# A change to a kernel

A Trainium2 kernel in Tile for eight cores. Each change is traced through the code before it is run; then its result is given, and at the end why.

## The inputs

From the reference program:

~~~python
D_MODEL = 1024
BATCH = 1
SEQ = 1024
DEPTH = 1
DEC_BATCH = 1
DEC_SEQ = 256
PAST_LEN = 128
GRID_W = 64
N_HEADS = 8
HEAD_DIM = 64
ATTN_WIDTH = N_HEADS * HEAD_DIM
CONV_WIDTH = D_MODEL - ATTN_WIDTH
WIN_H_MAX = 8
WIN_W = 16
Q_COL_BLOCK = 16
K_COL_BLOCK = Q_COL_BLOCK + WIN_W
D_FF = 2816
PROJ_WIDTH = 3 * ATTN_WIDTH + 3 * CONV_WIDTH + 2 * D_MODEL
DEEPNORM_ALPHA = (2 * DEPTH) ** 0.25
DEEPNORM_BETA = (8 * DEPTH) ** -0.25
LN_EPS = 1e-5
kernel_name = 'hybrid_natten_shortconv_deepnorm_encoder'
_first_inputs = setup_float32
_narrow_inputs = setup_float32
~~~

The reference program's inputs, by name, type and shape, before any split over the cores:

~~~text
x_prompt: bfloat16 [1, 1024, 1024]
x_sample: bfloat16 [1, 256, 1024]
w_in: bfloat16 [1, 1024, 5120]
b_in: bfloat16 [1, 5120]
attn_rpb: bfloat16 [1, 8, 15, 31]
sc_conv_w: bfloat16 [1, 3, 512]
sc_conv_b: bfloat16 [1, 512]
w_br_attn: bfloat16 [1, 512, 1024]
w_br_conv: bfloat16 [1, 512, 1024]
w_o: bfloat16 [1, 1024, 1024]
b_o: bfloat16 [1, 1024]
ln1_g: bfloat16 [1, 1024]
ln1_b: bfloat16 [1, 1024]
ffn_w_up: bfloat16 [1, 1024, 5632]
ffn_b_up: bfloat16 [1, 5632]
ffn_conv_w: bfloat16 [1, 3, 5632]
ffn_conv_b: bfloat16 [1, 5632]
ffn_w_down: bfloat16 [1, 2816, 1024]
ffn_b_down: bfloat16 [1, 1024]
ln2_g: bfloat16 [1, 1024]
ln2_b: bfloat16 [1, 1024]
~~~

## The kernel

This version passes the check below.

~~~python
import numpy as np
import concourse.bass as bass
from concourse import mybir
from concourse.masks import make_identity
BF = mybir.dt.bfloat16
F32 = mybir.dt.float32
OP = mybir.AluOpType
ACT = mybir.ActivationFunctionType
ALPHA = 2.0 ** 0.25
EPS = 1e-5
AXES = ("core_a", "core_b", "hbm")
NEG = -1e30
EARLY = 5
def input_shard_spec():
    return {
        "x_prompt": (None, AXES, None),
        "x_sample": (None, AXES, None),
        "attn_rpb": (None, AXES, None, None),
        "sc_conv_w": (None, None, AXES),
        "sc_conv_b": (None, AXES),
    }
def kernel(tc, ins, outs):
    nc = tc.nc
    pid = nc.partition_id()
    D = 1024
    KD = 8
    FF = 2816
    HT = 164
    xp = ins["x_prompt"][0]
    xs = ins["x_sample"][0]
    w_in = ins["w_in"][0]
    b_in = ins["b_in"][0]
    w_up = ins["ffn_w_up"][0]
    w_dn = ins["ffn_w_down"][0]
    qj = np.arange(64)
    js = np.clip(qj - 8, 0, 48)
    valid = (qj[None, :] >= js[:, None]) & (qj[None, :] < js[:, None] + 16)
    mask_np = np.where(valid, 0.0, NEG).astype(np.float32)
    mask_c = nc.inline_tensor(np.concatenate([mask_np, mask_np], 0), "attn_mask")
    pp = np.arange(128)
    tok_c = nc.inline_tensor(np.concatenate(
        [np.where(pp[:, None] % t == pp[None, :] % t, t / 128.0, 0.0) for t in (64, 32)], 1).astype(np.float32),
        "token_mean")
    edge_np = np.ones((8, 4), np.float32)
    edge_np[0, 0] = edge_np[0, 2] = 0.0
    edge_np[7, 1] = edge_np[7, 3] = 0.0
    edge_c = nc.inline_tensor(edge_np, "edge_mask")
    rpb_pad = nc.dram_tensor("rpb_pad", [64, 640], BF)
    from contextlib import ExitStack
    with ExitStack() as es:
        es.enter_context(tc.manual_schedule())
        P1 = es.enter_context(tc.sbuf_pool(name="p1", bufs=1))
        PE = es.enter_context(tc.sbuf_pool(name="pe", bufs=1))
        PW = es.enter_context(tc.sbuf_pool(name="pw", bufs=11))
        PR = es.enter_context(tc.sbuf_pool(name="pr", bufs=2))
        PH = es.enter_context(tc.sbuf_pool(name="ph", bufs=3))
        PS = es.enter_context(tc.psum_pool(name="ps", bufs=5))
        PT = es.enter_context(tc.psum_pool(name="pt", bufs=3))
        cursor = {"early": 0, "mid": 0, "late": 0}
        def shared(when, shape, dt, name):
            size = int(np.prod(shape[1:])) * (4 if dt == F32 else 2)
            off = cursor[when]
            cursor[when] = off + (size + 127) // 128 * 128
            return PE.tile(shape, dt, name=name, offset=off)
        def mm_bank():
            return PS.tile([128, 512], F32, name="mmb")
        def tr_bank(shape, dt):
            return PT.tile(shape, dt, name="trb")
        ident = P1.tile([128, 128], BF, name="ident")
        make_identity(nc, ident[:])
        ones = P1.tile([128, 128], BF, name="ones")
        nc.vector.memset(ones[:], 1.0 / D)
        half = P1.tile([128, 1], F32, name="half")
        nc.vector.memset(half[:], -0.5)
        ones_f = P1.tile([128, 1], F32, name="ones_f")
        nc.vector.memset(ones_f[:], 1.0)
        q = nc.gpsimd
        def wslot(shape):
            return PW.tile(shape, BF, name="wslot")
        xpn = shared("early", [128, D], BF, "xpn")
        xsn = shared("early", [32, D], BF, "xsn")
        nc.sync.dma_start(out=xpn[:], in_=xp)
        nc.sync.dma_start(out=xsn[:], in_=xs)
        rp = shared("early", [1, 640], BF, "rp")
        nc.vector.memset(rp[:], 0.0)
        rows = [shared("early", [128, 128], BF, f"rows{i}") for i in range(4)]
        for r in rows[::-1]:
            nc.vector.memset(r[:], 0.0)
        rA = shared("early", [128, 10, KD, 64], BF, "rA")
        rB = shared("early", [128, 10, KD, 64], BF, "rB")
        rS = shared("early", [128, 10, KD, 32], BF, "rS")
        nc.vector.memset(rA[:, 9], 0.0)
        nc.vector.memset(rB[:, 0], 0.0)
        nc.vector.memset(rS[:, 0:10:9], 0.0)
        wq = shared("early", [128, KD, 3, 2, 64], BF, "wq")
        w_in_k = w_in.rearrange("(k p) c -> p k c", p=128)
        for i in range(3):
            for h in range(2):
                nc.sync.dma_start(out=wq[:, :, i, h, :],
                                  in_=w_in_k[:, :, bass.ds(pid * 64 + (3 * h + i) * 512, 64)])
        Ts = shared("early", [128, 16, 64], BF, "Ts")
        Tn = shared("early", [128, 8, 64], BF, "Tn")
        q.dma_start(out=rp[:, 64:529], in_=ins["attn_rpb"][0, 0].rearrange("d c -> (d c)").unsqueeze(0))
        dummy = P1.tile([128, 4], F32, name="dummy")
        nc.scalar.activation(dummy[:, 0:1], half[:], ACT.Exp)
        junk = P1.tile([128, 512], BF, name="junk")
        nc.vector.memset(junk[:], 0.0)
        def warm(n):
            pb = mm_bank()
            for _ in range(n):
                nc.tensor.matmul(pb[:], lhsT=junk[:, 0:128], rhs=junk[:], start=True, stop=True)
        sxA = P1.tile([128, KD, 64], BF, name="sxA")
        sxB = P1.tile([128, KD, 64], BF, name="sxB")
        sxS = P1.tile([128, KD, 32], BF, name="sxS")
        xo = P1.tile([128, KD, HT], BF, name="xo")
        maskt = shared("early", [128, 64], F32, "maskt")
        pieces = [(rA[:, 1:9], sxA), (rB[:, 1:9], sxB), (rS[:, 1:9], sxS)]
        with tc.collective(replica_groups=[list(range(8))], shared_outs=[p_[0] for p_ in pieces], sems=3) as cc:
            for h in range(2):
                q.dma_start(out=rows[3][0:6, 64 * h:64 * h + 64],
                            in_=b_in[0:3072].rearrange("(g c) -> g c", g=6)[:, bass.ds(pid * 64, 64)])
            q.dma_start(out=rows[3][6:9, 64:128], in_=ins["sc_conv_w"][0])
            q.dma_start(out=rows[3][9:10, 64:128], in_=ins["sc_conv_b"][:, :])
            warm(3)
            tb = tr_bank([128, KD, 128], BF)
            for k in range(KD):
                nc.tensor.transpose(tb[:, k, :], xpn[:, k * 128:(k + 1) * 128], ident[:])
            nc.vector.tensor_copy(sxA[:], tb[:, :, 0:64])
            nc.vector.tensor_copy(sxB[:], tb[:, :, 64:128])
            tbs = tr_bank([128, KD, 32], BF)
            for k in range(KD):
                nc.tensor.transpose(tbs[:, k, :], xsn[:, k * 128:(k + 1) * 128], ident[0:32, 0:32])
            nc.vector.tensor_copy(sxS[:], tbs[:])
            incs = [cc.remote_dma_broadcast_einops(d, s_[:], remote_sem=sem, repeat="R p k t -> S p R k t")
                    for (d, s_), sem in zip(pieces, cc.sems)]
            for (d, s_), sem, inc in zip(pieces, cc.sems, incs):
                cc.wait_inc(sem, inc, acquire=[d])
        q.dma_start(out=rpb_pad[:, :], in_=rp[:].unsqueeze(1).to_broadcast([1, 64, 640]))
        nc.vector.tensor_copy(xo[:, :, 1:65], sxA[:])
        nc.vector.tensor_copy(xo[:, :, 65:129], sxB[:])
        nc.vector.tensor_copy(xo[:, :, 131:163], sxS[:])
        cw = ins["ffn_conv_w"][0]
        def rowload(tile, r0, n, src):
            q.dma_start(out=tile[r0:r0 + n, :], in_=src.rearrange("(n c) -> n c", c=128))
        rowload(rows[0], 88, 16, b_in[3072:5120])
        rowload(rows[0], 104, 8, ins["b_o"][0])
        rowload(rows[0], 112, 8, ins["ln1_g"][0])
        rowload(rows[0], 120, 8, ins["ln1_b"][0])
        rowload(rows[0], 0, 44, ins["ffn_b_up"][0])
        rowload(rows[0], 44, 44, cw[0])
        skew = bass.AP(rpb_pad, 79, [[639, 64], [31, 15], [1, 64]])
        q.dma_start(out=Ts[0:64, 0:15, :], in_=skew)
        q.dma_start(out=Ts[64:128, 1:16, :], in_=skew)
        q.dma_start(out=maskt[:], in_=mask_c[:, :])
        rowload(rows[1], 0, 44, cw[1])
        rowload(rows[1], 44, 44, cw[2])
        rowload(rows[2], 0, 44, ins["ffn_conv_b"][0])
        rowload(rows[2], 44, 8, ins["ffn_b_down"][0])
        def after_arrival(dma):
            tc.add_manual_dep(dma.ins, arrived.ins.name, mybir.DependencyInfo(
                mybir.DependencyClass.Sync, mybir.DependencyReason.DATA), reason="the all-gather goes first")
        pv = nc.vector.partition_id()
        arrived = nc.vector.tensor_copy(
            xo[:, :, 129:130], rA[:, bass.ds(pv + 2, 1), :, 0:1].rearrange("p r k t -> p (r k) t"))
        edge = P1.tile([128, 4], F32, name="edge")
        smalls = [(edge[:], edge_c[bass.ds(pid, 1), :].to_broadcast([128, 4]))]
        tok = P1.tile([128, 256], F32, name="tok")
        smalls.append((tok[:], tok_c[:, :]))
        g2 = [P1.tile([128, n], BF, name=f"g2{n}") for n in (512, 256)]
        b2 = [P1.tile([128, n], BF, name=f"b2{n}") for n in (512, 256)]
        for ts, src in ((g2, ins["ln2_g"][:, :]), (b2, ins["ln2_b"][:, :])):
            for t, n in zip(ts, (512, 256)):
                tk = n // 8
                for j in range(D // n):
                    smalls.append((t[tk * j:tk * j + tk, :], src[:, n * j:n * j + n].to_broadcast([tk, n])))
        def small():
            if smalls:
                o_, i_ = smalls.pop(0)
                nc.sync.dma_start(out=o_, in_=i_)
        wg = []
        for s in range(4):
            w = wslot([128, KD, 512])
            dma = nc.sync.dma_start(out=w[:], in_=w_in_k[:, :, 3072 + s * 512:3072 + (s + 1) * 512])
            if s == 0:
                after_arrival(dma)
            wg.append(w)
        wbr = []
        wba = ins["w_br_attn"][0].rearrange("(r p) c -> p r c", p=64)
        wbc = ins["w_br_conv"][0].rearrange("(r p) c -> p r c", p=64)
        for s in range(2):
            w = wslot([128, 8, 512])
            nc.sync.dma_start(out=w[0:64], in_=wba[:, :, s * 512:(s + 1) * 512])
            nc.sync.dma_start(out=w[64:128], in_=wbc[:, :, s * 512:(s + 1) * 512])
            small()
            wbr.append(w)
        wo = []
        w_o_k = ins["w_o"][0].rearrange("(k p) c -> p k c", p=128)
        for s in range(2):
            w = wslot([128, KD, 512])
            nc.sync.dma_start(out=w[:], in_=w_o_k[:, :, s * 512:(s + 1) * 512])
            small()
            wo.append(w)
        wu = []
        w_up_k = w_up.rearrange("(k p) c -> p k c", p=128)
        wd = []
        w_dn_k = w_dn.rearrange("(k p) c -> p k c", p=128)
        def load_up(ss, after=None):
            for s in ss:
                w = wslot([128, KD, 512])
                for h in range(2):
                    dma = nc.sync.dma_start(out=w[:, :, 256 * h:256 * h + 256],
                                            in_=w_up_k[:, :, FF * h + s * 256:FF * h + (s + 1) * 256])
                    if after is not None:
                        tc.add_manual_dep(dma.ins, after.ins.name, mybir.DependencyInfo(
                            mybir.DependencyClass.Sync, mybir.DependencyReason.DATA), reason="the all-to-all goes first")
                        after = None
                small()
                wu.append(w)
        def load_down():
            for s in range(6):
                n = 4 if s < 5 else 2
                w = wslot([128, 4, D])
                nc.sync.dma_start(out=w[:, 0:n, :], in_=w_dn_k[:, 4 * s:4 * s + n, :])
                wd.append(w)
        load_up(range(EARLY))
        warm(18)
        cols = P1.tile([128, 512], F32, name="cols")
        def columns(i):
            tb = tr_bank([128, 128], BF)
            nc.tensor.transpose(tb[:], rows[i][:], ident[:])
            nc.vector.tensor_copy(cols[:, i * 128:(i + 1) * 128], tb[:])
        columns(3)
        c_bup, c_w0, c_bg, c_bo, c_g1, c_b1 = 0, 44, 88, 104, 112, 120
        c_w1, c_w2, c_qkv, c_sc = 128, 172, 384, 390
        c_cb, c_bd = 256, 300
        def col(c):
            return cols[:, c:c + 1]
        qb = P1.tile([128, 4], F32, name="qb")
        nc.vector.memset(qb[0:64, 3:4], 0.125)
        nc.vector.memset(qb[64:128, 3:4], 1.0)
        nc.vector.tensor_scalar(qb[0:64, 0:1], cols[0:64, c_qkv:c_qkv + 1], 0.125, None, OP.mult)
        nc.vector.tensor_copy(qb[0:64, 1:3], cols[0:64, c_qkv + 1:c_qkv + 3])
        nc.vector.tensor_copy(qb[64:128, 0:3], cols[64:128, c_qkv + 3:c_qkv + 6])
        NT = 1280
        qkv = [shared("early", [128, NT], BF, f"qkv{i}") for i in range(3)]
        z = shared("early", [128, 1284], BF, "z")
        za = shared("mid", [128, 1284], BF, "za")
        for c0 in (0, 1025, 1026, 1283):
            nc.gpsimd.memset(z[64:128, c0:c0 + 1], 0.0)
        def part(ap, c):
            if c == 2:
                return ap[:, 1024:1280].rearrange("p (r t) -> p r t", t=32)
            return ap[:, 0:1024].rearrange("p (r h t) -> p r h t", h=2, t=64)[:, :, c, :]
        for c in range(3):
            src = (rA, rB, rS)[c]
            n = 512 if c < 2 else 256
            for i in range(3):
                pb = mm_bank()
                for k in range(KD):
                    nc.tensor.matmul(pb[:, 0:n], lhsT=wq[:, k, i].rearrange("p h c -> p (h c)"),
                                     rhs=src[:, 1:9, k, :], start=k == 0, stop=k == KD - 1)
                dst = part(qkv[i], c)
                sp = pb[:, 0:n].rearrange("p (r t) -> p r t", r=8)
                if i == 0:
                    nc.scalar.activation(dst, sp, ACT.Identity, bias=qb[:, 0:1], scale=qb[:, 3:4])
                elif i == 1:
                    nc.vector.tensor_scalar(dst, sp, qb[:, 1:2], None, OP.add)
                else:
                    nc.scalar.activation(dst, sp, ACT.Identity, bias=qb[:, 2:3])
            if c == 0:
                for h, n0 in ((0, 0), (1, 1)):
                    hp = slice(64 * h, 64 * h + 64)
                    mk = maskt[hp].unsqueeze(1)
                    nc.vector.tensor_tensor(Ts[hp, n0:n0 + 15], Ts[hp, n0:n0 + 15], mk.to_broadcast([64, 15, 64]), OP.add)
                    nc.vector.memset(Ts[hp, 15 * (1 - h)], 0.0)
                    nc.vector.tensor_copy(Tn[hp], Ts[hp, 3 + n0:11 + n0])
            if c == 1:
                nc.vector.tensor_copy(xo[:, :, 0:1], rB[:, bass.ds(pv, 1), :, 63:64].rearrange("p r k t -> p (r k) t"))
            if c == 2:
                nc.vector.tensor_copy(xo[:, :, 130:131], rS[:, bass.ds(pv, 1), :, 31:32].rearrange("p r k t -> p (r k) t"))
                nc.vector.tensor_copy(xo[:, :, 163:164], rS[:, bass.ds(pv + 2, 1), :, 0:1].rearrange("p r k t -> p (r k) t"))
            if c == 1:
                nc.vector.tensor_tensor(z[64:128, 1:1025], qkv[0][64:128, 0:1024], qkv[2][64:128, 0:1024], OP.mult)
        nc.vector.tensor_tensor(z[64:128, 1027:1283], qkv[0][64:128, 1024:1280], qkv[2][64:128, 1024:1280], OP.mult)
        qT, kT, vT = (t[0:64] for t in qkv)
        gbT = qkv[1][64:128]
        send = P1.tile([128, 8, HT], BF, name="send")
        recv = P1.tile([128, 8, HT], BF, name="recv")
        a2a = ExitStack()
        cc = a2a.enter_context(tc.collective(replica_groups=[list(range(8))], shared_outs=[recv[:]], sems=1))
        nc.gpsimd.memset(send[:, 0, 0:1], 0.0)
        nc.gpsimd.memset(send[:, 7, 129:130], 0.0)
        nc.gpsimd.memset(send[:, 0, 130:131], 0.0)
        nc.gpsimd.memset(send[:, 7, 163:164], 0.0)
        cs = lambda i: cols[64:128, c_sc + i:c_sc + i + 1]
        zb, ze = z[64:128], za[64:128, 1:1283]
        gp_ = nc.gpsimd
        gp_.tensor_scalar(ze, zb[:, 1:1283], cs(1), cs(3), OP.mult, OP.add)
        zt = shared("early", [128, 1284], BF, "zt")[64:128, 1:1283]
        for tap in (0, 2):
            gp_.tensor_scalar(zt, zb[:, tap:tap + 1282], cs(tap), None, OP.mult)
            gp_.tensor_tensor(ze, ze, zt, OP.add)
        gp_.tensor_tensor(send[64:128, :, 1:129], za[64:128, 1:1025].rearrange("p (s t) -> p s t", t=128),
                          gbT[:, 0:1024].rearrange("p (s t) -> p s t", t=128), OP.mult)
        gp_.tensor_tensor(send[64:128, :, 131:163], za[64:128, 1027:1283].rearrange("p (s t) -> p s t", t=32),
                          gbT[:, 1024:1280].rearrange("p (s t) -> p s t", t=32), OP.mult)
        def halos(eng, p0):
            s = send[p0:p0 + 64]
            eng.tensor_copy(s[:, 0:7, 129:130], s[:, 1:8, 1:2])
            eng.tensor_copy(s[:, 1:8, 0:1], s[:, 0:7, 128:129])
            eng.tensor_copy(s[:, 0:7, 163:164], s[:, 1:8, 131:132])
            eng.tensor_copy(s[:, 1:8, 130:131], s[:, 0:7, 162:163])
        halos(gp_, 64)
        st = P1.tile([128, 40], F32, name="st")
        gh = P1.tile([128, 16], F32, name="gh")
        tg = P1.tile([128, 16, HT], F32, name="tg")
        gates = iter(range(16))
        def gate():
            m = next(gates, None)
            if m is None:
                return
            pb = mm_bank()
            w = wg[m // 4]
            for k in range(KD):
                nc.tensor.matmul(pb[:, 0:HT], lhsT=w[:, k, (m % 4) * 128:(m % 4) * 128 + 128],
                                 rhs=xo[:, k, :], start=k == 0, stop=k == KD - 1)
            nc.scalar.activation(tg[:, m, :], pb[:, 0:HT], ACT.Tanh, bias=gh[:, m:m + 1], scale=0.5)
        Vn = shared("early", [128, 17, 64], BF, "Vn")
        groups = [(0, [128 * j for j in range(8)]), (8, [128 * j + 64 for j in range(7)]),
                  (15, [1024, 1152])]
        def v_group(base, offs):
            tb = tr_bank([128, 8, 64], BF)
            for j, o in enumerate(offs):
                nc.tensor.transpose(tb[:, j, :], vT[:, o:o + 128], ident[0:64, 0:64])
            nc.vector.tensor_copy(Vn[:, base:base + len(offs), :], tb[:, 0:len(offs), :])
        blocks = [(r, r + 1, True) for r in range(0, 16, 2)] + [(r, r + 1, False) for r in range(0, 4, 2)]
        state = {}
        def scores(n):
            i0, i1, prompt = blocks[n]
            nk = 512 if prompt else 256
            win = [min(max(i - 4, 0), 8) if prompt else 0 for i in (i0, i1)]
            tb0 = 0 if prompt else 1024
            bases = [w - i + 7 for w, i in zip(win, (i0, i1))]
            if bases[0] == bases[1]:
                assert bases[0] == 3
                table = Tn[:, 0:nk // 64, :]
            else:
                table = Ts[:, bases[0]:bases[0] + nk // 64, :]
            sb = mm_bank()
            for h, i in enumerate((i0, i1)):
                k0 = tb0 + 64 * win[h]
                nc.tensor.matmul(sb[64 * h:64 * h + 64, 0:nk], lhsT=qT[:, tb0 + 64 * i:tb0 + 64 * i + 64],
                                 rhs=kT[:, k0:k0 + nk], start=True, stop=True)
            s1 = PR.tile([128, 512], F32, name="s1")
            nm = st[:, 4 * n:4 * n + 1]
            nc.vector.tensor_tensor_reduce(s1[:, 0:nk], sb[:, 0:nk], table.rearrange("p a b -> p (a b)"),
                                           -1.0, 3e38, OP.add, OP.min, nm)
            pr = PR.tile([128, 512], BF, name="pr")
            sm = st[:, 4 * n + 1:4 * n + 2]
            nc.scalar.activation(pr[:, 0:nk], s1[:, 0:nk], ACT.Exp, bias=nm, scale=-1.0, accum_out=sm)
            state[n] = (win, nk, pr, sm)
        def normed(n):
            win, nk, pr, sm = state[n]
            rs = st[:, 4 * n + 2:4 * n + 3]
            nc.vector.reciprocal(rs, sm)
            pn = PR.tile([128, 512], BF, name="pn")
            nc.vector.tensor_scalar(pn[:, 0:nk], pr[:, 0:nk], rs, None, OP.mult)
            state[n] = (win, nk, pn)
        def turned(n):
            win, nk, pn = state[n]
            tb = tr_bank([128, 4, 128], BF)
            nch = nk // 128
            for c in range(nch):
                nc.tensor.transpose(tb[:, c, :], pn[:, c * 128:(c + 1) * 128], ident[:])
            pT = PR.tile([128, 4, 128], BF, name="pT")
            nc.vector.tensor_copy(pT[:, 0:nch, :], tb[:, 0:nch, :])
            state[n] = (win, nch, pT)
        def values(n):
            win, nch, pT = state.pop(n)
            i0, i1, prompt = blocks[n]
            yb = tr_bank([64, 128], F32)
            for h in range(2):
                for c in range(nch):
                    if not prompt:
                        vi = 15 + c
                    elif win[h] % 2 == 0:
                        vi = win[h] // 2 + c
                    else:
                        vi = 8 + (win[h] - 1) // 2 + c
                    nc.tensor.matmul(yb[:, 64 * h:64 * h + 64], lhsT=Vn[:, vi, :],
                                     rhs=pT[:, c, 64 * h:64 * h + 64], start=c == 0, stop=c == nch - 1)
            if prompt:
                nc.scalar.copy(send[0:64, i0 // 2, 1:129], yb[:])
            else:
                s0 = 4 * (i0 // 2)
                nc.scalar.copy(send[0:64, s0:s0 + 4, 131:163], yb[:].rearrange("p (s t) -> p s t", t=32))
        nb = len(blocks)
        for i in range(nb + 3):
            if i < nb:
                scores(i)
            if 1 <= i <= nb:
                normed(i - 1)
            if i < 3:
                v_group(*groups[i])
            if 1 <= i < 4:
                columns(i - 1)
            if i == 1:
                nc.vector.tensor_scalar(gh[:], cols[:, c_bg:c_bg + 16], 0.5, None, OP.mult)
            if i >= 1:
                gate()
            if 2 <= i < nb + 2:
                turned(i - 2)
            if i >= 3:
                values(i - 3)
        halos(nc.vector, 0)
        (rsem,) = cc.sems
        inc = cc.remote_dma_broadcast_einops(recv[:], send[:], remote_sem=rsem, rearrange="R p S t -> S p R t")
        cc.wait_inc(rsem, inc, acquire=[recv[:]])
        a2a.close()
        for _ in range(16):
            gate()
        xa = shared("late", [128, KD, HT], F32, "xa")
        for k in range(KD):
            nc.gpsimd.tensor_scalar(xa[:, k, :], xo[:, k, :], ALPHA, col(c_bo + k), OP.mult, OP.add)
        bup = cols[:, c_bup:c_bup + 44]
        w0 = cols[:, c_w0:c_w0 + 44]
        w2 = cols[:, c_w2:c_w2 + 44]
        vmin = shared("late", [128, HT], F32, "vmin")
        b1m = shared("late", [128, HT], BF, "b1m")
        cbias = shared("late", [128, 3, 44], F32, "cbias")
        ed = shared("late", [128, 44, 4], F32, "ed")
        ag = P1.tile([128, 16], F32, name="ag")
        em = P1.tile([128, 4], F32, name="em")
        def conv_constants():
            gp_.tensor_tensor(cbias[:, 0, :], bup, w0, OP.mult)
            gp_.tensor_tensor(cbias[:, 1, :], bup, w2, OP.mult)
            gp_.tensor_tensor(cbias[:, 2, :], bup, cols[:, c_w1:c_w1 + 44], OP.mult)
            gp_.tensor_tensor(cbias[:, 2, :], cbias[:, 2, :], cols[:, c_cb:c_cb + 44], OP.add)
            for i in range(2):
                gp_.tensor_tensor(cbias[:, 2, :], cbias[:, 2, :], cbias[:, i, :], OP.add)
            gp_.tensor_scalar(em[:], edge[:], -1.0, 1.0, OP.mult, OP.add)
            gp_.memset(vmin[:], EPS)
            gp_.memset(b1m[:], 1.0)
            for c0, st_, e0 in ((0, 163, 0), (129, 1, 1)):
                e1 = slice(e0, 4 if e0 == 0 else 3, 3 if e0 == 0 else 1)
                cc_ = slice(c0, c0 + st_ + 1, st_)
                gp_.tensor_scalar(vmin[:, cc_], em[:, e1], 1e36, EPS, OP.mult, OP.add)
                gp_.tensor_copy(b1m[:, cc_], edge[:, e1])
            gp_.tensor_scalar(b1m[:], b1m[:], col(c_b1), None, OP.mult)
            for i, side in ((0, 0), (1, 1), (2, 0), (3, 1)):
                gp_.tensor_scalar(ed[:, :, i], cbias[:, side, :], em[:, i:i + 1], None, OP.mult)
            gp_.tensor_scalar(ag[:, 0:8], cols[:, c_g1:c_g1 + 8], ALPHA, None, OP.mult)
            gp_.tensor_scalar(ag[:, 8:16], cols[:, c_b1:c_b1 + 8], ALPHA, None, OP.mult)
            gp_.tensor_tensor(ag[:, 8:16], ag[:, 8:16], cols[:, c_bd:c_bd + 8], OP.add)
        conv_constants()
        mT = shared("late", [128, KD, HT], BF, "mT")
        for m in range(8):
            pa = mm_bank()
            pc = mm_bank()
            w = wbr[m // 4]
            ms = slice((m % 4) * 128, (m % 4) * 128 + 128)
            for r in range(8):
                mm = nc.tensor.matmul(pa[:, 0:HT], lhsT=w[0:64, r, ms], rhs=recv[0:64, r, :], start=r == 0, stop=r == 7)
                nc.tensor.matmul(pc[:, 0:HT], lhsT=w[64:128, r, ms], rhs=recv[64:128, r, :], start=r == 0, stop=r == 7)
                if m == 0 and r == 0:
                    load_up(range(EARLY, 11), mm)
                    load_down()
            m1 = PR.tile([128, HT], F32, name="m1")
            m2 = PR.tile([128, HT], F32, name="m2")
            nc.vector.scalar_tensor_tensor(m1[:], tg[:, m, :], 1.0, pa[:, 0:HT], OP.add, OP.mult)
            nc.vector.scalar_tensor_tensor(m2[:], tg[:, 8 + m, :], 1.0, pc[:, 0:HT], OP.add, OP.mult)
            nc.gpsimd.tensor_tensor(mT[:, m, :], m1[:], m2[:], OP.add)
        y = shared("late", [128, KD, HT], BF, "y")
        ysq = shared("late", [128, KD, HT], BF, "ysq")
        pm = tr_bank([128, 512], F32)
        pq = tr_bank([128, 512], F32)
        nc.scalar.activation(dummy[:, 1:2], tg[:, 15, 0:1], ACT.Square)
        nc.scalar.activation(dummy[:, 2:3], dummy[:, 1:2], ACT.Sqrt)
        def mixed(pb, m):
            nc.vector.scalar_tensor_tensor(y[:, m, :], pb[:, 0:HT], 0.5, xa[:, m, :], OP.mult, OP.add)
            nc.scalar.activation(ysq[:, m, :], y[:, m, :], ACT.Square)
        def stats(k):
            nc.tensor.matmul(pm[:, 0:HT], lhsT=ones[:], rhs=y[:, k, :], start=k == 0, stop=k == KD - 1)
            nc.tensor.matmul(pq[:, 0:HT], lhsT=ones[:], rhs=ysq[:, k, :], start=k == 0, stop=k == KD - 1)
        pbs = [mm_bank() for _ in range(4)]
        for k in range(KD):
            for m in range(4):
                nc.tensor.matmul(pbs[m][:, 0:HT], lhsT=wo[0][:, k, m * 128:m * 128 + 128],
                                 rhs=mT[:, k, :], start=k == 0, stop=k == KD - 1)
        for m in range(4):
            mixed(pbs[m], m)
        for m in range(4, 8):
            pb = mm_bank()
            for k in range(KD):
                nc.tensor.matmul(pb[:, 0:HT], lhsT=wo[1][:, k, (m % 4) * 128:(m % 4) * 128 + 128],
                                 rhs=mT[:, k, :], start=k == 0, stop=k == KD - 1)
            mixed(pb, m)
            if m >= 5:
                for k in range(2 * (m - 5), 2 * (m - 4)):
                    stats(k)
        stats(6)
        stats(7)
        msq = shared("late", [128, HT], F32, "msq")
        var = shared("late", [128, HT], F32, "var")
        rstd = shared("late", [128, HT], BF, "rstd")
        nmr = shared("late", [128, HT], BF, "nmr")
        nc.scalar.activation(msq[:], pm[:, 0:HT], ACT.Square)
        nc.vector.scalar_tensor_tensor(var[:], pq[:, 0:HT], EPS, msq[:], OP.add, OP.subtract)
        warm(12)
        nc.vector.tensor_tensor(var[:], var[:], vmin[:], OP.max)
        nc.vector.reciprocal(var[:], var[:])
        nc.scalar.activation(rstd[:], var[:], ACT.Sqrt)
        nc.vector.tensor_tensor(nmr[:], pm[:, 0:HT], rstd[:], OP.mult)
        x1 = shared("late", [128, KD, HT], BF, "x1")
        xa1 = shared("late", [128, KD, HT], BF, "xa1")
        for k in range(KD):
            nc.vector.tensor_tensor(y[:, k, :], y[:, k, :], rstd[:], OP.mult)
            nc.vector.tensor_tensor(y[:, k, :], y[:, k, :], nmr[:], OP.subtract)
            if k == 0:
                nc.vector.scalar_tensor_tensor(x1[:, k, :], y[:, k, :], col(c_g1 + k), b1m[:], OP.mult, OP.add)
                continue
            if k in (3, 6):
                nc.vector.tensor_scalar(x1[:, k, :], y[:, k, :], col(c_g1 + k), col(c_b1 + k), OP.mult, OP.add)
            else:
                nc.scalar.activation(x1[:, k, :], y[:, k, :], ACT.Identity, bias=col(c_b1 + k), scale=col(c_g1 + k))
            gp_.tensor_tensor(x1[:, k, 129:131], x1[:, k, 129:131], edge[:, 1:3], OP.mult)
            gp_.tensor_tensor(x1[:, k, 0:164:163], x1[:, k, 0:164:163], edge[:, 0:4:3], OP.mult)
        nc.scalar.activation(dummy[:, 3:4], var[:, 0:1], ACT.Gelu_apprx_tanh)
        hT = shared("late", [128, 22, 162], BF, "hT")
        live = {}
        def up(m, banks, outer=None):
            w, mi = wu[m // 2], m % 2
            for gv in range(2):
                for k in range(KD) if outer is None else [outer]:
                    nc.tensor.matmul(banks[gv], lhsT=w[:, k, gv * 256 + mi * 128:gv * 256 + mi * 128 + 128],
                                     rhs=x1[:, k, :], start=k == 0, stop=k == KD - 1)
        def taps(m, banks):
            u1 = PH.tile([128, 2, 162], BF, name="u1")
            for gv in range(2):
                c = m + 22 * gv
                nc.scalar.activation(u1[:, gv, :], banks[gv][:, 1:163], ACT.Identity,
                                     bias=cbias[:, 2, c:c + 1], scale=col(c_w1 + c))
            e = ed[:, m:m + 23:22, :]
            for c0, st_, e0 in ((0, 130, 0), (127, 34, 1)):
                sl = u1[:, :, c0:c0 + st_ + 1:st_]
                gp_.tensor_tensor(sl, sl, e[:, :, e0:4:2], OP.subtract)
            live[m] = (banks, u1)
        def other_taps(m):
            banks, u1 = live[m]
            ac = PR.tile([128, 2, 162], BF, name="ac")
            h = PH.tile([128, 2, 162], BF, name="hh")
            for gv in range(2):
                c = m + 22 * gv
                nc.vector.scalar_tensor_tensor(ac[:, gv, :], banks[gv][:, 0:162], col(c_w0 + c), u1[:, gv, :],
                                               OP.mult, OP.add)
                nc.vector.scalar_tensor_tensor(h[:, gv, :], banks[gv][:, 2:164], col(c_w2 + c), ac[:, gv, :],
                                               OP.mult, OP.add)
            live[m] = h
        def glu(m):
            h = live.pop(m)
            gl = PR.tile([128, 162], BF, name="gl")
            nc.scalar.activation(gl[:], h[:, 0, :], ACT.Gelu_apprx_tanh)
            gp_.tensor_tensor(hT[:, m, :], gl[:], h[:, 1, :], OP.mult)
        first = [[mm_bank()[:, 0:HT] for _ in range(2)] for _ in range(2)]
        for k in range(KD):
            for m in range(2):
                up(m, first[m], k)
        for m in range(22 + 2):
            if m < 22:
                if m < 2:
                    banks = first[m]
                else:
                    b = mm_bank()
                    banks = [b[:, 0:HT], b[:, 256:256 + HT]]
                    up(m, banks)
                taps(m, banks)
            if 1 <= m < 23:
                other_taps(m - 1)
            if m >= 2:
                glu(m - 2)
            if 4 <= m < 4 + KD:
                for k in (m - 4,):
                    gp_.tensor_scalar(xa1[:, k, :], y[:, k, :], ag[:, k:k + 1], ag[:, 8 + k:9 + k], OP.mult, OP.add)
        o0 = outs[0][0].rearrange("(r b t) c -> t r b c", b=2, t=64)
        o1 = outs[1][0].rearrange("(r t) c -> t r c", t=32)
        groups = [(0, 64, 512, 0), (64, 64, 512, 0), (130, 32, 256, 1)]
        accs = []
        for t0, tk, n, v in groups:
            acc = tr_bank([128, n], F32)
            per = n // 128
            for k in range(KD):
                j = k // per
                nc.tensor.matmul(acc[tk * j:tk * j + tk, (k % per) * 128:(k % per) * 128 + 128],
                                 lhsT=xa1[:, k, t0 + 1:t0 + 1 + tk], rhs=ident[:],
                                 start=k % per == 0, stop=False, tile_position=(0, tk * j))
            accs.append(acc)
        outp = [wslot([128, 8, n]) for _, _, n, _ in groups]
        mvs = []
        def down(gi, ks):
            t0, tk, n, v = groups[gi]
            for k in ks:
                for j in range(D // n):
                    nc.tensor.matmul(accs[gi][tk * j:tk * j + tk, :], lhsT=hT[:, k, t0:t0 + tk],
                                     rhs=wd[k // 4][:, k % 4, j * n:(j + 1) * n],
                                     start=False, stop=k == 21, tile_position=(0, tk * j))
        epsm = P1.tile([128, 2], F32, name="epsm")
        gp_.memset(epsm[:, 0:1], 0.0)
        gp_.memset(epsm[:, 1:2], EPS)
        def moments(gi):
            bs = PH.tile([128, 6], F32, name="bs")
            mv = PH.tile([128, 2], F32, name="mv")
            nc.vector.bn_stats(bs[:], accs[gi][:])
            nc.vector.bn_aggr(mv[:], bs[:])
            nc.vector.scalar_tensor_tensor(mv[:, 1:2], mv[:, 0:1], mv[:, 0:1], mv[:, 1:2], OP.mult, OP.add)
            mvs.append(mv)
        def pooled(gi):
            t0, tk, n, v = groups[gi]
            sq = PH.tile([128, 8], F32, name="sq")
            pst = mm_bank()
            w = tok[:, 128 * v:128 * v + 128]
            nc.tensor.matmul(pst[:, 0:2], lhsT=w, rhs=epsm[:], start=True, stop=False)
            nc.tensor.matmul(pst[:, 0:2], lhsT=w, rhs=mvs[gi][:], start=False, stop=True)
            nc.vector.tensor_copy(sq[:, 0:2], pst[:, 0:2])
            nc.vector.scalar_tensor_tensor(sq[:, 2:3], sq[:, 0:1], sq[:, 0:1], sq[:, 1:2], OP.mult, OP.subtract)
            nc.vector.tensor_scalar(sq[:, 3:4], sq[:, 2:3], -1.0, EPS, OP.mult, OP.max)
            gp_.tensor_tensor(sq[:, 4:5], sq[:, 3:4], half[:], OP.pow)
            return sq
        def finish(gi, sq):
            t0, tk, n, v = groups[gi]
            t1 = shared("late", [128, n], F32, f"ln{gi}")
            nc.vector.scalar_tensor_tensor(t1[:], accs[gi][:], sq[:, 0:1], g2[v][:], OP.subtract, OP.mult)
            o = shared("late", [128, n], BF, f"o{gi}")
            nc.vector.scalar_tensor_tensor(o[:], t1[:], sq[:, 4:5], b2[v][:], OP.mult, OP.add)
            return cc.remote_dma_broadcast_einops(outp[gi][:], o[:], remote_sem=cc.sems[gi], repeat="R p c -> S p R c")
        with tc.collective(replica_groups=[list(range(8))], shared_outs=[g_[:] for g_ in outp], sems=3) as cc:
            incs = []
            down(0, range(22))
            moments(0)
            down(1, range(6))
            incs.append(finish(0, pooled(0)))
            down(1, range(6, 22))
            moments(1)
            down(2, range(10))
            sq = pooled(1)
            down(2, range(10, 22))
            incs.append(finish(1, sq))
            moments(2)
            incs.append(finish(2, pooled(2)))
            for g_, sem, inc in zip(outp, cc.sems, incs):
                cc.wait_inc(sem, inc, acquire=[g_[:]])
        for gi, (t0, tk, n, v) in enumerate(groups):
            for j in range(D // n):
                cs_ = slice(j * n, j * n + n)
                dst = o1[:, :, cs_] if v else o0[:, :, gi, cs_]
                (nc.sync if j % 2 else nc.scalar).dma_start(out=dst, in_=outp[gi][tk * j:tk * j + tk])
~~~

## The check

Each version is built for the chip and then run in the instruction-level simulator with its race detector on. The run must end, and the outputs must be finite and agree with the reference within bounds. A version can fail by a data race, a semaphore race, a deadlock, NaN or inf, wrong values, a read of memory that it has not written, or a refusal by the build. The simulator fills memory that was never written with NaN and refuses most reads of bytes that still belong to an earlier tile. Tile gives a tile its slot at its first write; tiles of one tag take their slots in the order in which the code first writes them, while other ready work may be reordered; a deadlock over slots is found when the kernel is built.

## Change 1, to the kernel above

~~~diff
--- before.py
+++ after.py
@@ -100,7 +100,16 @@
                                   in_=w_in_k[:, :, bass.ds(pid * 64 + (3 * h + i) * 512, 64)])
         Ts = shared("early", [128, 16, 64], BF, "Ts")
         Tn = shared("early", [128, 8, 64], BF, "Tn")
+        for h in range(2):
+            q.dma_start(out=rows[3][0:6, 64 * h:64 * h + 64],
+                        in_=b_in[0:3072].rearrange("(g c) -> g c", g=6)[:, bass.ds(pid * 64, 64)])
+        q.dma_start(out=rows[3][6:9, 64:128], in_=ins["sc_conv_w"][0])
+        q.dma_start(out=rows[3][9:10, 64:128], in_=ins["sc_conv_b"][:, :])
         q.dma_start(out=rp[:, 64:529], in_=ins["attn_rpb"][0, 0].rearrange("d c -> (d c)").unsqueeze(0))
+        nc.scalar.dma_start(out=rpb_pad[:, :], in_=rp[:].unsqueeze(1).to_broadcast([1, 64, 640]))
+        skew = bass.AP(rpb_pad, 79, [[639, 64], [31, 15], [1, 64]])
+        nc.scalar.dma_start(out=Ts[0:64, 0:15, :], in_=skew)
+        nc.scalar.dma_start(out=Ts[64:128, 1:16, :], in_=skew)
         dummy = P1.tile([128, 4], F32, name="dummy")
         nc.scalar.activation(dummy[:, 0:1], half[:], ACT.Exp)
         junk = P1.tile([128, 512], BF, name="junk")
@@ -116,11 +125,6 @@
         maskt = shared("early", [128, 64], F32, "maskt")
         pieces = [(rA[:, 1:9], sxA), (rB[:, 1:9], sxB), (rS[:, 1:9], sxS)]
         with tc.collective(replica_groups=[list(range(8))], shared_outs=[p_[0] for p_ in pieces], sems=3) as cc:
-            for h in range(2):
-                q.dma_start(out=rows[3][0:6, 64 * h:64 * h + 64],
-                            in_=b_in[0:3072].rearrange("(g c) -> g c", g=6)[:, bass.ds(pid * 64, 64)])
-            q.dma_start(out=rows[3][6:9, 64:128], in_=ins["sc_conv_w"][0])
-            q.dma_start(out=rows[3][9:10, 64:128], in_=ins["sc_conv_b"][:, :])
             warm(3)
             tb = tr_bank([128, KD, 128], BF)
             for k in range(KD):
@@ -135,7 +139,6 @@
                     for (d, s_), sem in zip(pieces, cc.sems)]
             for (d, s_), sem, inc in zip(pieces, cc.sems, incs):
                 cc.wait_inc(sem, inc, acquire=[d])
-        q.dma_start(out=rpb_pad[:, :], in_=rp[:].unsqueeze(1).to_broadcast([1, 64, 640]))
         nc.vector.tensor_copy(xo[:, :, 1:65], sxA[:])
         nc.vector.tensor_copy(xo[:, :, 65:129], sxB[:])
         nc.vector.tensor_copy(xo[:, :, 131:163], sxS[:])
@@ -148,14 +151,11 @@
         rowload(rows[0], 120, 8, ins["ln1_b"][0])
         rowload(rows[0], 0, 44, ins["ffn_b_up"][0])
         rowload(rows[0], 44, 44, cw[0])
-        skew = bass.AP(rpb_pad, 79, [[639, 64], [31, 15], [1, 64]])
-        q.dma_start(out=Ts[0:64, 0:15, :], in_=skew)
-        q.dma_start(out=Ts[64:128, 1:16, :], in_=skew)
-        q.dma_start(out=maskt[:], in_=mask_c[:, :])
         rowload(rows[1], 0, 44, cw[1])
         rowload(rows[1], 44, 44, cw[2])
         rowload(rows[2], 0, 44, ins["ffn_conv_b"][0])
         rowload(rows[2], 44, 8, ins["ffn_b_down"][0])
+        q.dma_start(out=maskt[:], in_=mask_c[:, :])
         def after_arrival(dma):
             tc.add_manual_dep(dma.ins, arrived.ins.name, mybir.DependencyInfo(
                 mybir.DependencyClass.Sync, mybir.DependencyReason.DATA), reason="the all-gather goes first")
@@ -229,7 +229,6 @@
             tb = tr_bank([128, 128], BF)
             nc.tensor.transpose(tb[:], rows[i][:], ident[:])
             nc.vector.tensor_copy(cols[:, i * 128:(i + 1) * 128], tb[:])
-        columns(3)
         c_bup, c_w0, c_bg, c_bo, c_g1, c_b1 = 0, 44, 88, 104, 112, 120
         c_w1, c_w2, c_qkv, c_sc = 128, 172, 384, 390
         c_cb, c_bd = 256, 300
@@ -238,9 +237,6 @@
         qb = P1.tile([128, 4], F32, name="qb")
         nc.vector.memset(qb[0:64, 3:4], 0.125)
         nc.vector.memset(qb[64:128, 3:4], 1.0)
-        nc.vector.tensor_scalar(qb[0:64, 0:1], cols[0:64, c_qkv:c_qkv + 1], 0.125, None, OP.mult)
-        nc.vector.tensor_copy(qb[0:64, 1:3], cols[0:64, c_qkv + 1:c_qkv + 3])
-        nc.vector.tensor_copy(qb[64:128, 0:3], cols[64:128, c_qkv + 3:c_qkv + 6])
         NT = 1280
         qkv = [shared("early", [128, NT], BF, f"qkv{i}") for i in range(3)]
         z = shared("early", [128, 1284], BF, "z")
@@ -259,6 +255,11 @@
                 for k in range(KD):
                     nc.tensor.matmul(pb[:, 0:n], lhsT=wq[:, k, i].rearrange("p h c -> p (h c)"),
                                      rhs=src[:, 1:9, k, :], start=k == 0, stop=k == KD - 1)
+                if c == 0 and i == 0:
+                    columns(3)
+                    nc.vector.tensor_scalar(qb[0:64, 0:1], cols[0:64, c_qkv:c_qkv + 1], 0.125, None, OP.mult)
+                    nc.vector.tensor_copy(qb[0:64, 1:3], cols[0:64, c_qkv + 1:c_qkv + 3])
+                    nc.vector.tensor_copy(qb[64:128, 0:3], cols[64:128, c_qkv + 3:c_qkv + 6])
                 dst = part(qkv[i], c)
                 sp = pb[:, 0:n].rearrange("p (r t) -> p r t", r=8)
                 if i == 0:
@@ -333,6 +334,9 @@
             for j, o in enumerate(offs):
                 nc.tensor.transpose(tb[:, j, :], vT[:, o:o + 128], ident[0:64, 0:64])
             nc.vector.tensor_copy(Vn[:, base:base + len(offs), :], tb[:, 0:len(offs), :])
+        xa = P1.tile([128, KD, HT], F32, name="xa")
+        for k in range(KD):
+            nc.gpsimd.tensor_scalar(xa[:, k, :], xo[:, k, :], ALPHA, col(c_bo + k), OP.mult, OP.add)
         blocks = [(r, r + 1, True) for r in range(0, 16, 2)] + [(r, r + 1, False) for r in range(0, 4, 2)]
         state = {}
         def scores(n):
@@ -419,40 +423,6 @@
         a2a.close()
         for _ in range(16):
             gate()
-        xa = shared("late", [128, KD, HT], F32, "xa")
-        for k in range(KD):
-            nc.gpsimd.tensor_scalar(xa[:, k, :], xo[:, k, :], ALPHA, col(c_bo + k), OP.mult, OP.add)
-        bup = cols[:, c_bup:c_bup + 44]
-        w0 = cols[:, c_w0:c_w0 + 44]
-        w2 = cols[:, c_w2:c_w2 + 44]
-        vmin = shared("late", [128, HT], F32, "vmin")
-        b1m = shared("late", [128, HT], BF, "b1m")
-        cbias = shared("late", [128, 3, 44], F32, "cbias")
-        ed = shared("late", [128, 44, 4], F32, "ed")
-        ag = P1.tile([128, 16], F32, name="ag")
-        em = P1.tile([128, 4], F32, name="em")
-        def conv_constants():
-            gp_.tensor_tensor(cbias[:, 0, :], bup, w0, OP.mult)
-            gp_.tensor_tensor(cbias[:, 1, :], bup, w2, OP.mult)
-            gp_.tensor_tensor(cbias[:, 2, :], bup, cols[:, c_w1:c_w1 + 44], OP.mult)
-            gp_.tensor_tensor(cbias[:, 2, :], cbias[:, 2, :], cols[:, c_cb:c_cb + 44], OP.add)
-            for i in range(2):
-                gp_.tensor_tensor(cbias[:, 2, :], cbias[:, 2, :], cbias[:, i, :], OP.add)
-            gp_.tensor_scalar(em[:], edge[:], -1.0, 1.0, OP.mult, OP.add)
-            gp_.memset(vmin[:], EPS)
-            gp_.memset(b1m[:], 1.0)
-            for c0, st_, e0 in ((0, 163, 0), (129, 1, 1)):
-                e1 = slice(e0, 4 if e0 == 0 else 3, 3 if e0 == 0 else 1)
-                cc_ = slice(c0, c0 + st_ + 1, st_)
-                gp_.tensor_scalar(vmin[:, cc_], em[:, e1], 1e36, EPS, OP.mult, OP.add)
-                gp_.tensor_copy(b1m[:, cc_], edge[:, e1])
-            gp_.tensor_scalar(b1m[:], b1m[:], col(c_b1), None, OP.mult)
-            for i, side in ((0, 0), (1, 1), (2, 0), (3, 1)):
-                gp_.tensor_scalar(ed[:, :, i], cbias[:, side, :], em[:, i:i + 1], None, OP.mult)
-            gp_.tensor_scalar(ag[:, 0:8], cols[:, c_g1:c_g1 + 8], ALPHA, None, OP.mult)
-            gp_.tensor_scalar(ag[:, 8:16], cols[:, c_b1:c_b1 + 8], ALPHA, None, OP.mult)
-            gp_.tensor_tensor(ag[:, 8:16], ag[:, 8:16], cols[:, c_bd:c_bd + 8], OP.add)
-        conv_constants()
         mT = shared("late", [128, KD, HT], BF, "mT")
         for m in range(8):
             pa = mm_bank()
@@ -470,6 +440,37 @@
             nc.vector.scalar_tensor_tensor(m1[:], tg[:, m, :], 1.0, pa[:, 0:HT], OP.add, OP.mult)
             nc.vector.scalar_tensor_tensor(m2[:], tg[:, 8 + m, :], 1.0, pc[:, 0:HT], OP.add, OP.mult)
             nc.gpsimd.tensor_tensor(mT[:, m, :], m1[:], m2[:], OP.add)
+        bup = cols[:, c_bup:c_bup + 44]
+        w0 = cols[:, c_w0:c_w0 + 44]
+        w2 = cols[:, c_w2:c_w2 + 44]
+        vmin = shared("late", [128, HT], F32, "vmin")
+        b1m = shared("late", [128, HT], BF, "b1m")
+        cbias = shared("late", [128, 3, 44], F32, "cbias")
+        ed = shared("late", [128, 44, 4], F32, "ed")
+        ag = P1.tile([128, 16], F32, name="ag")
+        em = P1.tile([128, 4], F32, name="em")
+        def conv_constants():
+            gp_.tensor_scalar(em[:], edge[:], -1.0, 1.0, OP.mult, OP.add)
+            gp_.memset(vmin[:], EPS)
+            gp_.memset(b1m[:], 1.0)
+            for c0, st_, e0 in ((0, 163, 0), (129, 1, 1)):
+                e1 = slice(e0, 4 if e0 == 0 else 3, 3 if e0 == 0 else 1)
+                cc_ = slice(c0, c0 + st_ + 1, st_)
+                gp_.tensor_scalar(vmin[:, cc_], em[:, e1], 1e36, EPS, OP.mult, OP.add)
+                gp_.tensor_copy(b1m[:, cc_], edge[:, e1])
+            gp_.tensor_scalar(b1m[:], b1m[:], col(c_b1), None, OP.mult)
+            gp_.tensor_tensor(cbias[:, 0, :], bup, w0, OP.mult)
+            gp_.tensor_tensor(cbias[:, 1, :], bup, w2, OP.mult)
+            gp_.tensor_tensor(cbias[:, 2, :], bup, cols[:, c_w1:c_w1 + 44], OP.mult)
+            gp_.tensor_tensor(cbias[:, 2, :], cbias[:, 2, :], cols[:, c_cb:c_cb + 44], OP.add)
+            for i in range(2):
+                gp_.tensor_tensor(cbias[:, 2, :], cbias[:, 2, :], cbias[:, i, :], OP.add)
+            for i, side in ((0, 0), (1, 1), (2, 0), (3, 1)):
+                gp_.tensor_scalar(ed[:, :, i], cbias[:, side, :], em[:, i:i + 1], None, OP.mult)
+            gp_.tensor_scalar(ag[:, 0:8], cols[:, c_g1:c_g1 + 8], ALPHA, None, OP.mult)
+            gp_.tensor_scalar(ag[:, 8:16], cols[:, c_b1:c_b1 + 8], ALPHA, None, OP.mult)
+            gp_.tensor_tensor(ag[:, 8:16], ag[:, 8:16], cols[:, c_bd:c_bd + 8], OP.add)
+        conv_constants()
         y = shared("late", [128, KD, HT], BF, "y")
         ysq = shared("late", [128, KD, HT], BF, "ysq")
         pm = tr_bank([128, 512], F32)
~~~

### Trace

**Step 1. The hunks, in order.**
- Hunk 1: the four loads into `rows[3]` move ahead of the `rp` load on the gpsimd queue. The `rpb_pad` store and both skewed `Ts` loads move to the scalar queue, before the first `Exp`.
- Hunk 2: those `rows[3]` loads leave the first collective block.
- Hunks 3 and 4: the old `rpb_pad` store and `Ts` loads go; the `maskt` load moves behind the `rows[2]` loads.
- Hunks 5 and 6: `columns(3)` and the three `qb` writes leave their old place.
- Hunk 7: they return after the first matmul chain, at `c == 0 and i == 0`. Touches one `trb` bank, `cols[:, 384:512]` and `qb`.
- Hunk 8: `xa` becomes a `P1` tile and its eight gpsimd writes move ahead of the attention loop. They read `xo` and `col(c_bo + k)`.
- Hunk 9: the old `xa`, the constants and `conv_constants()` are removed.
- Hunk 10: the constants return after the `mT` loop, with `em`, `vmin` and `b1m` first. Offsets of "late" tiles change.

**Step 2. Hunk 1: are the scalar-queue DMAs legal, and fed?**
`rp` gets `memset(rp[:], 0.0)` and then the gpsimd load of 64:529 before the store reads it. `rp`, `rpb_pad` and `Ts` are all BF, so there is no cast. The DMA page of the Trainium skill reserves casts for gpsimd; a plain copy from the scalar queue is allowed.
The load from `ins["attn_rpb"]` stays on `q`.

Does the skewed read see the store? Both are on one queue, and that same page says the queue does not order a later read behind an earlier write; the completion semaphore does. Tile derives that wait from the accesses to `rpb_pad`: the store names it directly and `skew` is an AP over the same handle. Range: the start is 79, the largest index is 79 + 63·639 + 14·31 + 63 = 40833, below 64·640 = 40960. The store covers all of it.

**Step 3. The `Ts` halves and their consumers.**
The first load fills rows 0..14 on partitions 0–63, the second rows 1..15 on partitions 64–127. Row 15 of the lower half and row 0 of the upper are still set by `memset(Ts[hp, 15 * (1 - h)], 0.0)` in the `c == 0` trip. `Ts` has its own "early" offset and nothing overlays it before then. `maskt` is loaded later on `q`, yet still before its vector read in program order. These close on their writers.

**Step 4. Hunk 2: do the `rows[3]` loads need the collective?**
They write ordinary local bytes. `rows` are zeroed in the `rows[::-1]` loop before them, and `columns(3)` reads them after. No `cc.sems` increment belongs to them, so no wait is removed along with them.

**Step 5. Hunk 7: is `qb` written before its first read?**
Trip c = 0, i = 0: eight matmuls into `pb`, then `columns(3)` transposes `rows[3]` into a `trb` bank (a different pool from `pb`) and copies it to `cols[:, 384:512]`. The vector writes of `qb` follow, reading 384..389 of `cols`. Then the activation reads `qb[:, 0:1]` and `qb[:, 3:4]`, the latter from the two memsets that stayed put. Trip i = 1 reads `qb[:, 1:2]`, written. `cs(i)` reads columns 390..393, also written by then.
The `trb` tag has three slots; the two earlier users, `tb` and `tbs`, are read out by vector copies before. No cycle appears.

**Step 6. Hunk 8: space.**
`xa` takes 8·164·4 = 5248 bytes per partition in `P1`. "Early" adds to about 56.7 thousand bytes, "late" is smaller, `PW` is 11·8192 = 90112, `P1` is about 35 thousand with `xa`, `PR` about 15 thousand, `PH` about 5 thousand. The total is near 202 thousand against about 212992 usable. It fits with more than 5 KiB left.

**Step 7. Hunk 8: who has written the operands of the moved `xa`?**
The line is `nc.gpsimd.tensor_scalar(xa[:, k, :], xo[:, k, :], ALPHA, col(c_bo + k), OP.mult, OP.add)`.
`xo`: 1:65, 65:129 and 131:163 come from the `sx` copies, 129 from `arrived`, 0 in the c = 1 trip, 130 and 163 in the c = 2 trip. All 164 columns precede the new place.

`col(c_bo + k)`: `c_bo` is 104, so k = 0 reads `cols[:, 104:105]`, k = 4 reads 108, and k = 7 reads 111. Which line writes 104..111? `columns(i)` writes `cols[:, i * 128:(i + 1) * 128]`, so those columns come from `columns(0)`. The calls are `columns(3)` in the projection loop, and `columns(i - 1)` under `if 1 <= i < 4` in the attention loop. `columns(0)` is therefore at trip i = 1 of a loop that stands after the moved `xa` lines.

Could scheduling put the write first? The read precedes the write in the code, so tracking makes the later vector copy wait for the gpsimd read, a write-after-read. The reverse order cannot be derived. Could the bytes be filled otherwise? `cols` is a `P1` tile with one slot and no memset; only 384:512 has been written at that point. `rows[0]` holds `b_o`, but not yet in `cols`.

So all eight `xa` instructions add an operand from never-written memory, which the simulator holds as NaN. All of `xa` is NaN, on every schedule and every core.

**Step 8. Where the NaN goes.**
`mixed` computes `y = pb * 0.5 + xa`, so `y` is NaN; `ysq`, `pm` and `pq` follow, then `x1` and the outputs. No select or clamp removes it from `y`. The tile itself has a writer, `columns(3)`, and belongs to no earlier tile, so the ownership refusal does not apply; what appears is the NaN value in an instruction's result.

**Step 9. Remaining places.**
`gh` reads `cols` 88..103 at i = 1 after `columns(0)`, unchanged. In hunk 10, `conv_constants` stands after the loop, so `cols` is complete; `em` is written before `vmin` and `ed` read it, and `cbias` before `ed`. `vmin`, `b1m`, `cbias`, `ed` and `ag` are first consumed after `stats(7)` or later.
`mT` now begins at "late" offset 0, over `za` and `xpn`. Both are last read before the all-to-all is sent, and the `mT` write follows on gpsimd with tracked dependencies.

**Step 10. Weighing.**
The certain fault is the read of `cols[:, 104:112]` ahead of `columns(0)`. No race or cycle precedes it: the order between read and write is fixed, only the wrong way round. It could be named a read of unwritten memory, but the bytes lie in a live, partly written tile filled with NaN, so the forecast is NaN on the way, first in `xa`.

Verdict before the run: it produces NaN or inf (chance of passing: 3 in 100).

### Result

The version read memory that it had not written, or went out of bounds.

~~~text
concourse.bass_interp.WorkerFailure: Worker process crashed during simulation: 1 (exit code 1), 2 (exit code 1), 3 (exit code 1), 4 (exit code 1), 5 (exit code 1)
Worker 1 raised RuntimeError: Attempt to read data for sbuf tensor cols_299 (id: 49) accessed memory that's uninitialized
(The other workers' errors are in this exception's `raised`, and on stderr.)
~~~

## Trying a fix

Step 7 found this fault. The message's `cols_299` is `cols`, and the uninitialized bytes fit `col(c_bo + k)`, columns 104..111, read before `columns(0)` in attention trip 1. The outcome is a refused read, not the forecast NaN. The eight `xa` writes must follow that call.

~~~diff
--- before.py
+++ after.py
@@ -336,6 +336,4 @@
             nc.vector.tensor_copy(Vn[:, base:base + len(offs), :], tb[:, 0:len(offs), :])
         xa = P1.tile([128, KD, HT], F32, name="xa")
-        for k in range(KD):
-            nc.gpsimd.tensor_scalar(xa[:, k, :], xo[:, k, :], ALPHA, col(c_bo + k), OP.mult, OP.add)
         blocks = [(r, r + 1, True) for r in range(0, 16, 2)] + [(r, r + 1, False) for r in range(0, 4, 2)]
         state = {}
@@ -411,4 +409,6 @@
             if i == 1:
                 nc.vector.tensor_scalar(gh[:], cols[:, c_bg:c_bg + 16], 0.5, None, OP.mult)
+                for k in range(KD):
+                    nc.gpsimd.tensor_scalar(xa[:, k, :], xo[:, k, :], ALPHA, col(c_bo + k), OP.mult, OP.add)
             if i >= 1:
                 gate()
~~~

At `i == 1`, `columns(0)` has written `cols[:, 0:128]`, so columns 104..111 have a writer before each `xa` read, and `xo` is complete. The eight writes still precede the all-to-all. `xa` stays in `P1`, so the space total is unchanged. The first fault may have hidden one in the reordered "late" tiles or the scalar-queue loads, but their recounted orders close, so a pass is likely. Chance of passing: 91 in 100.

The patched version passed the check.

The pass confirms that the patched version gives the `xa` reads a writer; it was not run on a chip. The patch cures the fault and keeps `xa` in `P1`. It gives up only the place ahead of the attention loop: the eight writes now stand in trip 1, after `columns(0)`. By the code, calling `columns(0)` before the old place would also give the reads a writer; that was not run. Neither the reordered "late" tiles nor the scalar-queue loads were tested alone.

## Why change 1 failed

The deciding rule is how dependencies are tracked: they follow the order in which the code issues accesses, so a later write waits for an earlier read and cannot feed it.

Before the change the same lines stood after the loop and `a2a.close()`, when `columns(0)` had long written its slice.

On a chip (not run) `cols` would hold leftover bytes there. `xa` would add them in place of `b_o`, and `mixed` carries `xa` into every output. The code settles that harm.

The trace in hindsight. The trace found the right lines, but the predicted failure was wrong: the run refused the read instead of letting NaN appear.

Step 7 decided it by finding the writer of columns 104 to 111. Its "All of `xa` is NaN" is false in this run: the read itself raised the error, so no `xa` value is shown.

Step 8's "what appears is the NaN value in an instruction's result" is false: what appeared was a RuntimeError. Its chain of NaN from `y` to the outputs is therefore not shown either. Step 10's "the forecast is NaN on the way" fails for the same reason. Being part of a live, partly written tile did not exempt those bytes. Step 9 leaves one tile out: `mT` takes 2624 bytes and `xpn` ends at 2048, so `mT` also lies over the start of `xsn`, which is last read by the transposes before the all-gather.

The recounted sums agree: 5248 bytes for `xa`, index 40833 below 40960, "early" 56704 bytes. Beyond the build and what ran before this read, the failing result settles none of the closed doubts. The patched version keeps every other hunk of the change and passed, so the check found no fault in them together.

To carry over. When a computation is moved earlier in the code, above a loop or not, find for each operand slice the writes that cover it and confirm that they stand earlier in the code. A write to other columns of the same tile does not initialise the slice, and in this run the simulator refused the read itself.
